# A change to a kernel

A Trainium2 kernel in raw Bass. Each change is traced through the code before it is run; then its result is given, and at the end why.

## The inputs

From the reference program:

~~~python
D_MODEL = 1024
BATCH = 1
SEQ = 256
DEPTH = 2
N_MIXERS = 3
D_PLE = 256
NORM_EPS = 1e-6
Q_BLOCK = 128
NEG_INF = -1e30
MLA_HEADS = 16
MLA_Q_RANK = 384
MLA_KV_RANK = 256
MLA_NOPE = 64
MLA_ROPE = 32
MLA_V = 64
ROPE_THETA = 10000.0
DIL_PATTERNS = ((128, 1), (512, 4), (2048, 16))
DIL_GROUPS = len(DIL_PATTERNS)
DIL_HEADS = 16
DIL_HEAD_DIM = 64
REL_BUCKETS = 32
REL_MAX_DIST = 2048
FOX_HEADS = 16
FOX_HEAD_DIM = 64
D_FF = -(-8 * D_MODEL // (3 * 256)) * 256
HEAD_DIM = 64
N_MIX_HEADS = D_MODEL // HEAD_DIM
CONV_WIDTH = D_MODEL // 4
CONV_GROUPS = CONV_WIDTH // HEAD_DIM
RET_HEADS = (N_MIX_HEADS - CONV_GROUPS) // 2
MOBA_HEADS = N_MIX_HEADS - CONV_GROUPS - RET_HEADS
RET_WIDTH = RET_HEADS * HEAD_DIM
MOBA_WIDTH = MOBA_HEADS * HEAD_DIM
IN_COLS = 4 * RET_WIDTH + 3 * MOBA_WIDTH + 3 * CONV_WIDTH
CONV_K = 3
RET_CHUNK = 128
MOBA_BLOCK = 256
MOBA_TOPK = 3
MOBA_Q_CHUNK = 16
REL_MAX_DIST_2 = 128
ROPE_BASE = 10000.0
DN_ALPHA = (2.0 * DEPTH) ** 0.25
def setup_inputs(seed=0):
    out = dict(first_inputs(seed))
    for name, value in second_inputs(seed + 1).items():
        if name != "x":
            out[name + "_2"] = value
    return out
def setup_inputs(seed=0):
    import zlib
    import numpy as np
    out = dict(_drawn_inputs(seed))
    spreads = {}
    factors = {'rel_bias_2': 4.709}
    for name, (base, spread) in spreads.items():
        noise = np.random.default_rng([zlib.crc32(name.encode()), seed]).standard_normal(out[name].shape)
        drawn = base * np.exp(spread * noise) if base else spread * noise
        out[name] = jnp.asarray(drawn.astype(out[name].dtype))
    for name, factor in factors.items():
        out[name] = (out[name] * factor).astype(out[name].dtype)
    return out
~~~

## The kernel

This version passes the check below. Parts that the changes do not touch are left out, as marked.

~~~python
from contextlib import ExitStack, contextmanager
import math
import numpy as np
import concourse.bass as bass
from concourse import mybir
F32 = mybir.dt.float32
F32R = mybir.dt.float32r
I32 = mybir.dt.int32
BF16 = mybir.dt.bfloat16
ALU = mybir.AluOpType
ACT = mybir.ActivationFunctionType
AX = mybir.AxisListType
P = 128
SEQ = 256
TB = SEQ // P
D = 1024
KT = D // P
D_FF = 2816
# ... lines 19 to 27 stand in the diff
MLA_A = MLA_Q + MLA_KV + ROPE
MLA_HD = NOPE + ROPE
MLA_GROUP = 4
MLA_STEPS = 16 // MLA_GROUP
DIL = ((128, 1), (512, 4), (2048, 16))
NG = len(DIL)
PAIRS = 8
HD = 64
RH = 6
RW = RH * HD
BUCKETS = 32
CAUSAL_W = P + 2 * P
SPAN = 3 * P
NEG = -1e30
RMS_EPS, LN_EPS = 1e-6, 1e-5
ALPHA = 4.0 ** 0.25
MLA_WIDTHS = (3 * MLA_GROUP * MLA_HD, 2 * MLA_GROUP * NOPE, 2 * MLA_GROUP * MLA_V)
DIL_WIDTHS = (W, W, W, 3 * 384, 3 * 384, 2 * 384)
PROJ_N, FFN_OUT_N = KT // 2, FT // 2
TAIL1 = PROJ_N + FT + FFN_OUT_N + PROJ_N + 1
TAIL2 = PROJ_N + FT + FFN_OUT_N
MIX2_WIDTHS = (W,) * 9 + (3 * 384, 3 * 384, 2 * 384) + (W,) * 3
STAGES = (
    ("w_mla_a", 1, (W, W, W)),
    ("w_mla_heads", MLA_STEPS, MLA_WIDTHS),
    ("w_tail0", TAIL1 // GROUP, (W,) * GROUP),
    ("w_dil", PAIRS, DIL_WIDTHS),
    ("w_tail1", TAIL1 // GROUP, (W,) * GROUP),
    ("w_mix2", 1, MIX2_WIDTHS),
    ("w_tail2", TAIL2 // GROUP, (W,) * GROUP), ("w_tail2b", 1, (W,) * (TAIL2 % GROUP)),
    ("w_mix3", 1, MIX2_WIDTHS),
    ("w_tail3", TAIL2 // GROUP, (W,) * GROUP), ("w_tail3b", 1, (W,) * (TAIL2 % GROUP)),
)
CHUNKS = sum(n * len(ws) for _, n, ws in STAGES)
C_MLA_A = 0
C_MLA = 3
C_TAIL0 = C_MLA + MLA_STEPS * 3
C_DIL = C_TAIL0 + TAIL1
C_TAIL1 = C_DIL + PAIRS * 6
C_L2 = C_TAIL1 + TAIL1
C_L3 = C_L2 + len(MIX2_WIDTHS) + TAIL2
FIRST = (C_TAIL0, C_TAIL1, C_L2 + len(MIX2_WIDTHS), C_L3 + len(MIX2_WIDTHS))
C_WO = FIRST
C_IN = tuple(c + PROJ_N for c in FIRST)
C_OUT = tuple(c + FT for c in C_IN)
C_GATE = tuple(c + FFN_OUT_N for c in C_OUT[:2])
C_PROJ = tuple(c + PROJ_N for c in C_GATE)
C_MIX = (C_MLA_A, C_DIL, C_L2, C_L3)
TURN_TILES = (8, 5, 8, 8, 8, 8, 8, 8, 3, 8, 8, 3, 8)
(T_MLA, T_MLA_C, T_FFN0, T_PLE0, T_DIL, T_FFN1, T_PLE1,
 T_MIX2, T_RET2, T_FFN2, T_MIX3, T_RET3, T_FFN3) = range(len(TURN_TILES))
T_FFN = (T_FFN0, T_FFN1, T_FFN2, T_FFN3)
TURN_HALVES = tuple((n + 3) // 4 for n in TURN_TILES)
TURN_BANKS = tuple(TB * n for n in TURN_HALVES)
BANKS_BEFORE = tuple(sum(TURN_BANKS[:t]) for t in range(len(TURN_TILES)))
TURN_AT = {T_MLA_C: (0, 1, 2, 7), T_PLE0: (2, 3, 4, 5), T_FFN0: (7, 0, 1, 2), T_DIL: (0, 1, 2, 3), T_FFN1: (5, 6, 7, 2), T_MIX2: (0, 1, 2, 3),
           T_FFN2: (4, 5, 2, 3), T_FFN3: (4, 5, 2, 3),
           T_RET2: (6, 7), T_RET3: (6, 7)}
Y_AT = {("wo", 0): (3, 5), ("wo", 1): (0, 3), ("out", 0): (0, 6)}
# ... lines 87 to 97 stand in the diff
def turn_at(t):
    return TURN_AT.get(t, (4, 5, 6, 7))
def turn_parts(t, tb):
    for k in range(TURN_HALVES[t]):
        b = tb * TURN_HALVES[t] + k
        yield b, turn_at(t)[b], range(4 * k, min(4 * k + 4, TURN_TILES[t]))
def y_at(name, l):
    return Y_AT.get((name, l), (0, 2))
def y_chunk(name, l):
    return {"wo": lambda: C_WO[l] + PROJ_N, "out": lambda: C_OUT[l] + FFN_OUT_N, "proj": lambda: C_PROJ[l] + 1}[name]() - 1
def rows_of(t):
    return TB * (t - T_FFN0)
def build(nc, x, pT, positions, inv_freq, gain_fm, gain_rows, onehot, rel_table, rel_table_2, causal, decay,
          ret_cos, ret_sin, ffn_conv, mix_conv, identity, weights, out):
    heads_all = NG * 16 + RH
    bias_rows = nc.dram_tensor("bias_rows", [heads_all, SPAN], F32, kind="Internal").ap()
    bias_tiles = nc.dram_tensor("bias_tiles", [heads_all, P, 2 * P], F32, kind="Internal").ap()
    ctx = ExitStack()
    with ctx:
        def sb(name, shape, dt=F32, at=ctx):
            return at.enter_context(nc.sbuf_tensor(name, shape, dt))
        def sem(name):
            return ctx.enter_context(nc.semaphore(name))
        with ExitStack() as part:
            raw = sb("raw", [P, SLOTS, W], F32, part)
        w_lo = sb("w_lo", [P, SLOTS, W], F32R)
        w_hi = sb("w_hi", [P, SLOTS, W], F32R)
        h = sb("h", [P, TB, D])
        t1 = sb("t1", [P, TB, D])
        xt_hi = sb("xt_hi", [P, KT, SEQ], F32R)
        xt_lo = sb("xt_lo", [P, KT, SEQ], F32R)
        ot_hi = sb("ot_hi", [P, KT, SEQ], F32R)
        ot_lo = sb("ot_lo", [P, KT, SEQ], F32R)
        p_raw = sb("p_raw", [P, 2, 2, SEQ])
        gbuf = sb("gbuf", [P, 2, D])
        ident = sb("ident", [P, P])
        mask = sb("mask", [P, CAUSAL_W])
        gains = sb("gains", [P, len(GAINED), KT])
        fconv = sb("fconv", [P, 2, FT, 3])
        mconv = sb("mconv", [P, 2, 2, 3])
        rcos = sb("rcos", [P, TB, HD // 2])
# ... lines 139 to 159 left out
        with ExitStack() as part:
            ht_hi = sb("ht_hi", [P, FT, SEQ], F32R, part)
            ht_lo = sb("ht_lo", [P, FT, SEQ], F32R, part)
# ... lines 163 to 202 left out
        psum = ctx.enter_context(nc.psum_tensor("psum", [P, 8, BANK], F32))
# ... lines 204 to 213 left out
        landed = [sem(f"landed{s}") for s in range(SLOTS)]
        hi_split = sem("hi_split")
        lo_split = sem("lo_split")
        chunk_used = sem("chunk_used")
# ... lines 218 to 234 left out
        rows_copied = sem("rows_copied")
# ... lines 236 to 238 left out
        r_turned = sem("r_turned")
# ... lines 240 to 312 left out
        def _(sp):
            def load_x(tb):
                sp.dma_start(h[:, tb, :], x[tb * P:(tb + 1) * P, :]).then_inc(x_in[tb], 16)
            def stream(name, i, u, c):
                width = STAGE_WIDTHS[name][u]
                off = sum(STAGE_WIDTHS[name][:u])
                if c >= SLOTS:
                    sp.wait_ge(chunk_used, c - SLOTS + 1)
                src = weights[name][i, :, off:off + width]
                sp.dma_start(raw[:, c % SLOTS, 0:width], src).then_inc(landed[c % SLOTS], 16)
# ... lines 323 to 349 left out
        def _(pool):
            for c, width in enumerate(WIDTHS):
                s = c % SLOTS
                pool.wait_ge(hi_split, c + 1)
                nc.gpsimd.tensor_tensor(w_lo[:, s, 0:width], raw[:, s, 0:width], w_hi[:, s, 0:width].bitcast(F32),
                                        ALU.subtract).then_inc(lo_split, 1)
        @block.tensor
        def _(pe):
            def mm(dst, lhsT, rhs, start, stop):
                return nc.tensor.matmul(dst, lhsT, rhs, start=start, stop=stop)
            def split_x(dst, x_hi, x_lo, hi, lo, start, stop):
                mm(dst, x_hi, hi, start, False)
                mm(dst, x_hi, lo, False, False)
                return mm(dst, x_lo, hi, False, stop)
            def split_w(dst, hi, lo, x_hi, x_lo, start, stop):
                mm(dst, hi, x_hi, start, False)
                mm(dst, hi, x_lo, False, False)
                return mm(dst, lo, x_hi, False, stop)
            def chunk(c, cols):
                pe.wait_ge(lo_split, c + 1)
                s = c % SLOTS
                n = W // cols
                return (w_hi[:, s, 0:n * cols].rearrange("p (k n) -> p k n", n=cols),
                        w_lo[:, s, 0:n * cols].rearrange("p (k n) -> p k n", n=cols))
            def arrive(t, tb, kt):
                if t is not None and kt % 4 == 0:
                    pe.wait_ge(xt_ready, BANKS_BEFORE[t] + tb * TURN_HALVES[t] + kt // 4 + 1)
            def rows_product(c, cols, kts, lhs, banks, first, last, t=None):
                hi, lo = chunk(c, cols)
                for tb in range(TB):
                    tok = slice(tb * P, (tb + 1) * P)
                    for j, kt in enumerate(kts):
                        arrive(t, tb, kt)
                        ins = split_x(banks[tb], lhs[0][:, kt, tok], lhs[1][:, kt, tok], hi[:, j, :], lo[:, j, :],
                                      first and j == 0, last and j == len(kts) - 1)
                ins.then_inc(chunk_used, 1)
            def begin(t, cs, cols, part):
                last = len(cs) - 1
                views = []
                for k, c in enumerate(cs):
                    if k == last:
                        turn_block(t, 1)
                    views.append(chunk(c, cols))
# ... lines 393 to 399 stand in the diff
                    firsts, bank = ROWS_AT[t][0], ROWS_AT[t][tb][k]
                    if tb == 1 and bank in firsts:
                        pe.wait_ge(rows_copied, TB * BEGUN_BEFORE[t] + firsts.index(bank) + 1)
                    for kt in range(KT):
                        arrive(t, tb, kt)
                        ins = split_x(psum[:, bank, 0:2 * P], xt_hi[:, kt, tok], xt_lo[:, kt, tok],
                                      hi[:, kt, :], lo[:, kt, :], kt == 0, kt == KT - 1)
                    ins.then_inc(chunk_used if tb == 1 else rows_made, 1)
                views = []
                for k in range(held):
                    if k == held - 1:
# ... lines 411 to 419 stand in the diff
                            at = half * SEQ + tb * P
# ... lines 421 to 427 stand in the diff
                    f = slice(half * P, (half + 1) * P)
                    for kt in range(KT):
                        ins = split_w(psum[:, bank, half * SEQ:(half + 1) * SEQ], hi[:, kt, f], lo[:, kt, f],
                                      xt_hi[:, kt, :], xt_lo[:, kt, :], kt == 0, kt == KT - 1)
                ins.then_inc(chunk_used, 1)
            def wide_chunk(c, m, n, lhs, at, down=False):
                hi, lo = chunk(c + m, D)
                for tb in range(TB):
                    ins = wide_block(tb, m, hi, lo, n, lhs, at, down)
                ins.then_inc(chunk_used, 1)
            def wide_block(tb, m, hi, lo, n, lhs, at, down=False, midway=None):
                tok = slice(tb * P, (tb + 1) * P)
                dst = [psum[:, at[tb] + nb, :] for nb in range(2)]
                col = [slice(nb * BANK, (nb + 1) * BANK) for nb in range(2)]
                for j in range(2):
                    if midway is not None and j == 1:
                        midway()
                    start, stop = m + j == 0, m == n - 1 and j == 1
                    kt = 2 * (n - 1 - m if down else m) + j
                    a_hi, a_lo = lhs[0][:, kt, tok], lhs[1][:, kt, tok]
                    for nb in range(2):
                        mm(dst[nb], a_hi, hi[:, j, col[nb]], start, False)
                    for nb in range(2):
                        mm(dst[nb], a_hi, lo[:, j, col[nb]], False, False)
                    for nb in range(2):
                        ins = mm(dst[nb], a_lo, hi[:, j, col[nb]], False, stop)
                return ins
            def wide_end(c, n, lhs, at, then, late, down=False, ready=lambda k: None):
                first = n - HOLD
                views = []
                for k in range(HOLD):
                    views.append(chunk(c + first + k, D))
                    ready(k)
                    ins = wide_block(0, first + k, *views[k], n, lhs, at, down)
                ins.then_inc(y0_ready, 1)
                for k, view in enumerate(views):
                    if k == HOLD - 1 and then is not None:
                        turn_early = lambda: turn_block(then, 0)
                        if not late:
                            turn_early()
                        ins = wide_block(1, first + k, *view, n, lhs, at, down, turn_early if late else None)
                    else:
                        ins = wide_block(1, first + k, *view, n, lhs, at, down)
                    ins.then_inc(chunk_used, 1)
            def turn_block(t, tb, src=h):
                pe.wait_ge(rows_ready, rows_of(t) + tb + 1)
                turn_tiles(t, tb, src)
            def turn_tiles(t, tb, src):
                for b, bank, kts in turn_parts(t, tb):
                    for n, kt in enumerate(kts):
                        ins = nc.tensor.transpose(psum[:, bank, n * P:(n + 1) * P], src[:, tb, kt * P:(kt + 1) * P], ident[:, :])
                    ins.then_inc(turned, 1)
            def turn_r(count, t):
                pe.wait_ge(r_ready, count)
                for tb in range(TB):
                    ins = mm(psum[:, R_AT[t], tb * P:(tb + 1) * P], rstd[:, tb:tb + 1].to_broadcast([P, P]), ident[:, :], True, True)
                ins.then_inc(r_turned, 1)
# ... lines 485 to 497 stand in the diff
                pe.wait_ge(hidden_ready, l * FT + FT)
                wide_end(C_OUT[l], FFN_OUT_N, (ht_hi, ht_lo), y_at("out", l), (T_PLE0, T_PLE1, T_MIX3, None)[l], l >= 2)
            ot = (ot_hi, ot_lo)
            def wo(l, m):
                wide_chunk(C_WO[l], m, PROJ_N, ot, y_at("wo", l), l >= 2)
            def wo_part(l, m):
                hi, lo = chunk(C_WO[l] + m, D)
                return lambda tb, midway=None: wide_block(tb, m, hi, lo, PROJ_N, ot, y_at("wo", l), False, midway)
            def ple(l, t, then):
                gate_at, proj_at = (0, 2), (4, 6)
                def gate_part(m, hi, lo, tb):
                    arrive(t, tb, 0)
                    arrive(t, tb, 4)
                    return wide_block(tb, m, hi, lo, PROJ_N, xt, gate_at)
                begin(t, range(C_GATE[l], C_GATE[l] + 3), D, gate_part)
                gate3 = chunk(C_GATE[l] + 3, D)
                wide_block(0, 3, *gate3, PROJ_N, xt, gate_at).then_inc(gate0_ready, 1)
                pe.wait_ge(p_ready, l + 1)
                proj = chunk(C_PROJ[l], D)
                wide_block(0, 0, *proj, 1, ot, proj_at).then_inc(y0_ready, 1)
                wide_block(1, 3, *gate3, PROJ_N, xt, gate_at).then_inc(chunk_used, 1)
                turn_block(then, 0)
                wide_block(1, 0, *proj, 1, ot, proj_at).then_inc(chunk_used, 1)
            pe.wait_ge(ident_in, 16)
            for tb in range(TB):
                pe.wait_ge(x_in[tb], 16)
                turn_tiles(T_MLA, tb, h)
            for half in range(2):
                rows_product(half, BANK, range(4 * half, 4 * half + 4), xt,
                             [psum[:, 0, :], psum[:, 2, :]], half == 0, half == 1, T_MLA)
            rows_product(2, MLA_A - BANK, range(KT), xt,
                         [psum[:, 1, 0:MLA_A - BANK], psum[:, 3, 0:MLA_A - BANK]], True, True)
            pe.wait_ge(a_copied, TB)
            for tb in range(TB):
                turn_tiles(T_MLA_C, tb, a_rows)
            gq, gk = MLA_GROUP * MLA_HD, MLA_GROUP * NOPE
            def mla_gemm(at, t=None):
                c = C_MLA + 3 * at
                rows_product(c, gq, range(3), xt, [psum[:, 3, 0:gq], psum[:, 4, 0:gq]], True, True, t)
                if t is not None:
# ... lines 538 to 623 left out
            wo3(1, lambda: turn_block(T_FFN0, 0)).then_inc(chunk_used, 1)
            ffn(0)
            ple(0, T_PLE0, T_DIL)
            def d_tiles(u, pair):
# ... lines 628 to 631 left out
                tiles_product(C_DIL + 6 * pair + u, u % 2)
            def d_values(n, pair):
# ... lines 634 to 636 left out
                rows_product(C_DIL + 6 * pair + 3 + n, 3 * P, kts, xt, [psum[:, 3, 0:3 * P], psum[:, 4, 0:3 * P]],
# ... lines 638 to 644 left out
                for g in range(NG):
                    q, k = dqk[rows, par, g, 0, :], dqk[rows, par, g, 1, :]
                    mm(psum[:, 5, g * P:(g + 1) * P], q[:, 0:P], k[:, 0:P], True, True)
                    ins = mm(flat[:, 6 * BANK + g * SEQ:6 * BANK + (g + 1) * SEQ], q[:, P:SEQ], k[:, :], True, True)
                ins.then_inc(d_scored, 1)
            def d_turn(pair, hh):
                pe.wait_ge(d_exped, 4 * pair + 2 * hh + 2)
                for j in range(3 * NG):
                    ins = nc.tensor.transpose(flat[:, 5 * BANK + j * P:5 * BANK + (j + 1) * P],
                                              prob1[:, j * P:(j + 1) * P], ident[:, :])
                ins.then_inc(d_turned, 1)
            def d_values_sum(pair, par):
                pe.wait_ge(d_pt, 2 * pair + 2)
                pe.wait_ge(d_copied, pair + 1)
                if pair > 0:
                    pe.wait_ge(d_ready, pair)
                pe.wait_ge(d_inverted, 2 * pair + 2)
                for qb in range(2):
                    spread(2, SEQ + qb * P, qb, 0)
                for g in range(NG):
                    for hh in range(2):
                        rows = slice(64 * hh, 64 * hh + 64)
                        mm(psum[rows, 2, 0:P], dv[:, par, 0, g, hh, :], probT1[:, hh, g, :], g == 0, g == NG - 1)
                for g in range(NG):
                    for kb in range(2):
                        for hh in range(2):
                            rows = slice(64 * hh, 64 * hh + 64)
                            ins = mm(psum[rows, 2, P:SEQ], dv[:, par, kb, g, hh, :], probT1[:, hh, NG + 2 * g + kb, :],
                                     g == 0 and kb == 0, g == NG - 1 and kb == 1)
                ins.then_inc(d_summed, 1)
            def d_step(pair):
                par, nxt = pair % 2, pair + 1
                d_scores(pair, par, 0)
                d_tiles(0, nxt)
                d_turn(pair, 0)
                d_tiles(1, nxt)
                d_scores(pair, par, 1)
                d_tiles(2, nxt)
                d_turn(pair, 1)
                d_values(0, nxt)
# ... lines 685 to 692 stand in the diff
            for pair in range(PAIRS - 1):
                d_step(pair)
            last = PAIRS - 1
            d_scores(last, 1, 0)
            pe.wait_ge(d_ready, 2)
            pe.wait_ge(d_copied, PAIRS)
            wo(1, 0)
            d_turn(last, 0)
            pe.wait_ge(d_ready, 4)
            wo1 = wo_part(1, 1)
            wo1(0)
            d_scores(last, 1, 1)
            pe.wait_ge(d_ready, 6)
            wo2 = wo_part(1, 2)
            wo2(0)
            d_turn(last, 1)
            wo1(1).then_inc(chunk_used, 1)
            d_values_sum(last, 1)
            pe.wait_ge(d_ready, PAIRS)
            wo3 = wo_part(1, 3)
            wo3(0).then_inc(y0_ready, 1)
            wo2(1).then_inc(chunk_used, 1)
            wo3(1, lambda: turn_block(T_FFN1, 0)).then_inc(chunk_used, 1)
            ffn(1)
            ple(1, T_PLE1, T_MIX2)
            for l in (2, 3):
                n = l - 2
                c = C_MIX[l]
                t = (T_MIX2, T_MIX3)[n]
                def mix_bank(b, tb):
                    return psum[:, b % 2 + 2 * tb, :]
                def mix_part(k, hi, lo, tb):
                    b, half = divmod(k, 2)
                    arrive(t, tb, 4 * half)
                    tok = slice(tb * P, (tb + 1) * P)
                    for j in range(4):
                        kt = 4 * half + j
                        ins = split_x(mix_bank(b, tb), xt_hi[:, kt, tok], xt_lo[:, kt, tok], hi[:, j, :], lo[:, j, :],
                                      kt == 0, kt == KT - 1)
                    return ins
# ... lines 733 to 811 left out
        @block.scalar
        def _(act):
            def hi_part(c):
                s = c % SLOTS
                act.wait_ge(landed[s], 16 * (c // SLOTS + 1))
                width = WIDTHS[c]
                nc.scalar.activation(w_hi[:, s, 0:width], raw[:, s, 0:width], ACT.Copy).then_inc(hi_split, 1)
            begun = [0]
            def ahead(c, lead=2):
                while begun[0] < min(c + lead + 1, CHUNKS):
                    hi_part(begun[0])
                    begun[0] += 1
            def turn_hi_block(t, dst, tb):
                tok = slice(tb * P, (tb + 1) * P)
                for b, at, kts in turn_parts(t, tb):
                    act.wait_ge(turned, BANKS_BEFORE[t] + b + 1)
                    for n, kt in enumerate(kts):
                        src = psum[:, at, n * P:(n + 1) * P]
                        if t in GAINED:
                            ins = nc.scalar.activation(dst[:, kt, tok], src, ACT.Copy, scale=table_of(gains, GAINED, t, kt))
                    if t not in GAINED:
                        ins = nc.scalar.activation(dst[:, kts.start:kts.stop, tok],
                                                   psum[:, at, 0:len(kts) * P].rearrange("p (k t) -> p k t", t=P), ACT.Copy)
                    ins.then_inc(turned_hi, 1)
            def squares(tb, src, col, n=D, at=0):
                return nc.scalar.activation(unused[tb][:, at:at + src.shape[-1]], src, ACT.Square, scale=n ** -0.5,
                                            accum_out=stat[:, col:col + 1])
            def h_squares(tb):
                squares(tb, h[:, tb, :], 2 * TB + tb).then_inc(h_squared, 1)
            def y_squares(y, tb):
                if tb == 0:
                    act.wait_ge(y0_ready, YS.index(y) + 1)
                else:
                    act.wait_ge(chunk_used, y_chunk(*y) + 1)
                rows = y_rows(y, tb)
                for half in range(2):
                    squares(tb, rows[:, half * BANK:(half + 1) * BANK], 2 * tb + half, at=half * BANK).then_inc(squared, 1)
            def border(t, y, c, normed):
                held = BEGUN.get(t, 0)
                for tb in range(TB):
                    if y is not None:
# ... lines 853 to 860 stand in the diff
                        act.wait_ge(rows_ready, rows_of(t) + tb + 1)
                        h_squares(tb)
                ahead(c + 1, LEAD)
                copy_rows(t, 0, range(max(held - 2, 0), held))
                ahead(c + 2, LEAD)
                copy_rows(t, 1, range(held))
            def copy_rows(t, tb, ks):
                for k in ks:
                    if tb == 0:
                        act.wait_ge(rows_made, BEGUN_BEFORE[t] + k + 1)
                    else:
                        act.wait_ge(chunk_used, FIRST_OF[t] + k + 1)
                    nc.scalar.activation(first_rows[:, k, tb, :], psum[:, ROWS_AT[t][tb][k], 0:2 * P],
                                         ACT.Copy).then_inc(rows_copied, 1)
            def load_gain(row, slot):
                act.dma_start(gbuf[:, slot, :], gain_rows[row:row + 1, :].to_broadcast([P, D])).then_inc(g_in[slot], 16)
            def ffn(l):
                func = ACT.Silu if l < 2 else ACT.Gelu
                ahead(C_IN[l], LEAD)
                for u in range(FT):
                    act.wait_ge(conv_ready, l * FT + u + 1)
                    nc.scalar.activation(gate[:, u % LANES, :], conv[:, u % LANES, :], func).then_inc(gate_ready, 1)
                    ahead(C_IN[l] + u + 1, LEAD)
                if l < 2:
                    nc.scalar.activation(ot_hi[:, 0:2, :], p_raw[:, l], ACT.Copy).then_inc(p_hi_ready, 1)
                else:
                    load_norm(2 * (l - 2) + 1)
                for m in range(1, FFN_OUT_N - 1):
                    ahead(C_OUT[l] + m, LEAD)
                last = C_OUT[l] + FFN_OUT_N - 1
                if l < 2:
                    border((T_PLE0, T_PLE1)[l], ("out", l), last, False)
                elif l == 2:
                    border(T_MIX3, None, last, False)
            def load_norm(count):
                act.wait_ge(rows_ready, rows_of((T_FFN2, T_MIX3, T_FFN3)[count - 1]) + TB)
                for slot in range(2):
                    load_gain(4 + 2 * count + slot, slot)
            def ple(l, then):
                for m in range(PROJ_N):
                    ahead(C_GATE[l] + m, LEAD)
# ... lines 902 to 908 left out
                border(then, None, C_PROJ[l], then == T_DIL)
            ahead(-2)
# ... lines 911 to 913 left out
            ahead(-1)
# ... lines 915 to 917 left out
            ahead(0)
            load_gain(0, 0)
            load_gain(1, 1)
            for c in range(1, 3):
                ahead(c)
# ... lines 923 to 940 left out
            def mla_heads(at, between=None, after=None):
                c = C_MLA + 3 * at
                ahead(c)
# ... lines 944 to 964 left out
                ahead(c + 1)
# ... lines 966 to 995 left out
            ahead(C_MLA + 2)
# ... lines 997 to 1003 left out
            ahead(C_MLA + 5)
# ... lines 1005 to 1008 left out
            for step in range(1, MLA_STEPS - 1):
# ... lines 1010 to 1012 left out
                ahead(C_MLA + 3 * step + 5)
                mla_out(step)
            last = MLA_STEPS - 1
            ahead(C_WO[0])
            mla_exp(last)
            ahead(C_WO[0] + 1)
            mla_pT(last)
            ahead(C_WO[0] + 1, LEAD)
            mla_out(last)
            ahead(C_WO[0] + 2, LEAD)
            border(T_FFN0, ("wo", 0), C_WO[0] + 3, True)
            load_gain(2, 0)
            ffn(0)
            ple(0, T_DIL)
# ... lines 1027 to 1035 left out
            def d_chunk(u, pair):
                ahead(C_DIL + 6 * pair + u)
            def d_copy(pair):
                par = pair % 2
                act.wait_ge(chunk_used, C_DIL + 6 * pair + 6)
# ... lines 1041 to 1059 left out
                d_chunk(0, nxt)
                d_exp(pair, 0)
                d_chunk(1, nxt)
                d_pcopy(pair, 0)
                d_chunk(2, nxt)
                d_exp(pair, 1)
                d_chunk(3, nxt)
                d_pcopy(pair, 1)
                d_chunk(4, nxt)
                d_out(pair)
                d_chunk(5, nxt)
                d_copy(nxt)
            act.wait_ge(tiles_stored, 16)
            load_dbias(0, 0)
            for u in range(6):
                d_chunk(u, 0)
            act.wait_ge(r_ready, 3)
            d_copy(0)
            for pair in range(PAIRS - 1):
                d_step(pair)
            last = PAIRS - 1
            d_exp(last, 0)
            ahead(C_WO[1])
            d_pcopy(last, 0)
            ahead(C_WO[1] + 1)
            d_exp(last, 1)
            d_pcopy(last, 1)
            ahead(C_WO[1] + 1, LEAD)
            d_out(last)
            ahead(C_WO[1] + 2, LEAD)
            border(T_FFN1, ("wo", 1), C_WO[1] + 3, True)
            load_gain(4, 0)
            ffn(1)
            ple(1, T_MIX2)
            load_gain(5, 1)
            for l in (2, 3):
                n = l - 2
                c = C_MIX[l]
                act.wait_ge(rows_ready, rows_of((T_MIX2, T_MIX3)[n]) + TB)
                m_src = bias_tiles[NG * 16:, :, :].rearrange("h q k -> q h k")
                act.dma_start(mbias[:, :, near], m_src[:, :, P:2 * P]).then_inc(mbias_in, 16)
# ... lines 1101 to 1108 stand in the diff
                        src = psum[:, b % 2 + 2 * tb, :]
                        if b < 2:
                            ins = nc.scalar.activation(ret[:, tb, b * BANK:(b + 1) * BANK], src, ACT.Copy)
                        else:
                            nc.scalar.activation(ret[:, tb, 2 * BANK:3 * RW], src[:, 0:split], ACT.Copy)
# ... lines 1114 to 1140 stand in the diff
                nc.scalar.activation(probT2[:, 16:18, :].rearrange("p j q -> p (j q)"), psum[:, 1, 0:SEQ],
                                     ACT.Copy).then_inc(m_pt, 1)
                nc.scalar.activation(probT2[:, 0:16, :].rearrange("p j q -> p (j q)"), flat[:, 4 * BANK:],
                                     ACT.Copy).then_inc(m_pt, 1)
                act.wait_ge(ret_centered, n + 1)
                nc.scalar.activation(t1[:, :, RW:2 * RW], psum[:, 2:4, 0:RW], ACT.Square).then_inc(ret_squared, 1)
                ahead(c + 14, LEAD)
                if n == 1:
                    load_norm(2)
                act.wait_ge(m_summed, n + 1)
                nc.scalar.activation(ot_hi[:, 3:6, :].rearrange("p j t -> p (j t)"), flat[:, 4 * BANK:4 * BANK + 3 * SEQ],
                                     ACT.Copy).then_inc(m_hi, 1)
                ahead(C_WO[l], LEAD)
                for tb in range(TB):
                    turn_hi_block((T_RET2, T_RET3)[n], ot_hi, tb)
                for m in range(1, PROJ_N - 1):
                    ahead(C_WO[l] + m, LEAD)
                border(T_FFN[l], None, C_WO[l] + PROJ_N - 1, False)
                ffn(l)
        @block.vector
        def _(dve):
            v = nc.vector
            steps = [0, None, 0]
            def step(ins):
                steps[0] += 1
                ins.then_inc(dve_step, 1)
                dve.wait_ge(dve_step, steps[0] if steps[1] is None else steps[0] + steps[1] * steps[2])
            @contextmanager
            def loop(n, per):
                begin = steps[0]
                with dve.Fori(0, n) as i:
                    steps[1:] = [i, per]
                    yield i
                assert steps[0] - begin == per, (steps[0] - begin, per)
                steps[0] = begin + per * n
                steps[1:] = [None, 0]
            def rsqrt_begin(rounds):
                for a, y, half, w in rounds:
                    v.tensor_scalar(half, a, -0.5, None, ALU.mult)
                    ins = v.tensor_scalar(w.bitcast(I32), a.bitcast(I32), 1, None, ALU.logical_shift_right)
                step(ins)
# ... lines 1182 to 1212 left out
            def r_rows(rb, count, t):
                dve.wait_ge(r_turned, count)
                step(v.tensor_copy(rb[:, :], psum[:, R_AT[t], 0:SEQ]))
# ... lines 1216 to 1257 left out
            def ffn(l):
                def tile(u, i):
                    bank = psum[:, FFN_AT[l] + u % LANES, :]
                    j = u if i is None else u + LANES + LANES * i
                    if i is None and j < BEGUN[T_FFN[l]]:
                        dve.wait_ge(rows_turned, BEGUN_BEFORE[T_FFN[l]] + j + 1)
                    else:
                        dve.wait_ge(chunk_used, C_IN[l] + j + 1)
# ... lines 1266 to 1276 left out
                    dve.wait_ge(gate_ready, l * FT + j + 1)
# ... lines 1278 to 1283 left out
                full = FT // LANES
# ... lines 1285 to 1289 left out
                for u in range(full * LANES, FT):
# ... lines 1291 to 1294 left out
            def ple(l, then):
                for tb in range(TB):
# ... lines 1297 to 1301 left out
                    turn_lo_block(then, xt_hi, xt_lo, tb)
# ... lines 1303 to 1407 left out
            add_rms_y(("wo", 0), 0, 1, T_FFN0)
            rms_r()
            r_rows(rb_ffn, 1, T_FFN0)
            ffn(0)
            add_rms_y(("out", 0), 1, 1, T_PLE0)
            ple(0, T_DIL)
            rms_r()
            r_rows(rb_dil, 2, T_DIL)
            def d_qk(u, par, pair, begun=False):
                if begun:
                    dve.wait_ge(rows_turned, BEGUN_BEFORE[T_DIL] + u + 1)
                else:
                    dve.wait_ge(chunk_used, C_DIL + 6 * pair + u + 1)
                v.tensor_tensor(dqk[:, par, u], psum[:, u % 2, :].rearrange("p (a t) -> p a t", a=2),
                                rb_dil[:, :].unsqueeze(1).to_broadcast([P, 2, SEQ]), ALU.mult).then_inc(dqk_copied, 1)
            def d_step(pair, par, loads, ahead=True):
                dve.wait_ge(dbias_in[par], 16 * 4 * loads)
                for hh in range(2):
# ... lines 1426 to 1434 left out
                    if ahead:
# ... lines 1436 to 1444 left out
            for u in range(NG):
                d_qk(u, 0, 0, u < BEGUN[T_DIL])
# ... lines 1447 to 1451 left out
            add_rms_y(("wo", 1), 0, 2, T_FFN1)
            rms_r()
            r_rows(rb_ffn, 3, T_FFN1)
            ffn(1)
            add_rms_y(("out", 1), 1, 2, T_PLE1)
            ple(1, T_MIX2)
            for l in (2, 3):
# ... lines 1459 to 1535 left out
                layer_norm(("out", l), 4 + 2 * n, T_MIX3 if l == 2 else None)
# ... lines 1537 to 1588 left out
def pack(a):
# ... lines 1590 to 1600 left out
    rounds = lambda chunks: [chunks[i:i + GROUP] for i in range(0, len(chunks) // GROUP * GROUP, GROUP)]
    for l, w_o in ((0, a["mla_w_o"][0]), (1, a["dil_w_o"][0])):
        out[f"w_tail{l}"] = rounds(wide(w_o) + paired(a["ffn_w_in"][l], FT, 0, D_FF) + wide(a["ffn_w_out"][l])
                                   + wide(a["ple_w_gate"][l]) + wide(a["ple_w_proj"][l]))
    wd = a["dil_w_qkv"][0]
    steps = []
    for i in range(PAIRS):
        at = lambda g, kind: (3 * g + kind) * D + i * P
        vcols = np.concatenate([np.arange(at(g, 2), at(g, 2) + P) for g in range(NG)])
        steps.append([paired(wd, 1, at(g, 0), at(g, 1))[0] for g in range(NG)] + by_three(wd, vcols))
    out["w_dil"] = steps
    for l in (2, 3):
        w = a["w_in_2"][l - 2]
        mq, cb = 4 * RW, 7 * RW
        chunks = [tile(w, range(4 * hf, 4 * hf + 4), slice(b * BANK, (b + 1) * BANK)) for b in range(3) for hf in range(2)]
        chunks += paired(w, 3, mq, mq + RW) + by_three(w, slice(mq + 2 * RW, mq + 3 * RW))
        chunks += [tile(w, range(0, KT), slice(cb + b * 2 * P, cb + (b + 1) * 2 * P)) for b in (1, 2, 0)]
        out[f"w_mix{l}"] = [chunks]
        rest = wide(a["w_out_2"][l - 2])[::-1] + paired(a["w_up_2"][l - 2], FT, 0, D_FF) + wide(a["w_down_2"][l - 2])
        out[f"w_tail{l}"] = rounds(rest)
        out[f"w_tail{l}b"] = [rest[len(rest) // GROUP * GROUP:]]
    return {name: np.stack([np.concatenate(it, axis=1) for it in its]) for name, its in out.items()}
def kernel(**inputs):
    import concourse.bacc as bacc
    from concourse.bass_utils import run_bass_kernel_spmd
    a = {name: np.asarray(v) for name, v in inputs.items()}
    feat = lambda g: g.reshape(-1, P).T
    ones = np.ones((P, KT), np.float32)
    norm_g = a["norm_g"]
    c_gain = np.concatenate([feat(a["mla_q_norm"][0]), feat(a["mla_kv_norm"][0]), ones[:, 0:3]], axis=1)
    by_turn = {T_MLA: feat(norm_g[0, 0]), T_MLA_C: c_gain, T_FFN0: feat(norm_g[0, 2]),
               T_DIL: feat(norm_g[1, 0]), T_FFN1: feat(norm_g[1, 2])}
    arrays = constants()
    arrays["x"] = a["x"][0]
    arrays["pT"] = np.ascontiguousarray(a["p"][:, 0].transpose(0, 2, 1).reshape(2, 2, P, SEQ).transpose(2, 0, 1, 3))
    arrays["positions"] = np.ascontiguousarray(a["positions"][0].reshape(TB, P).T)
    arrays["gain_fm"] = np.stack([by_turn[t] for t in GAINED], axis=1)
    arrays["gain_rows"] = np.stack([norm_g[0, 1], norm_g[0, 3], norm_g[1, 1], norm_g[1, 3]] + [
        a[n][l] for l in range(2) for n in ("ln1_g_2", "ln1_b_2", "ln2_g_2", "ln2_b_2")])
    arrays["rel_table"] = a["rel_bias"]
    arrays["rel_table_2"] = a["rel_bias_2"]
# ... lines 1642 to 1648 stand in the diff
    streams = {name: dram(name, v) for name, v in weights.items()}
    out = nc.dram_tensor("out", [SEQ, D], F32, kind="ExternalOutput").ap()
    build(nc, weights=streams, out=out, **aps)
    got = run_bass_kernel_spmd(nc, [{**arrays, **weights}], core_ids=[0])
    return got.results[0]["out"].reshape(1, SEQ, D)
~~~

## The check

Each version is built for the chip and then run in the instruction-level simulator with its race detector on. The run must end, and the outputs must be finite and agree with the reference within bounds. A version can fail by a data race, a semaphore race, a deadlock, NaN or inf, wrong values, a read of memory that it has not written, or a refusal by the build. The simulator fills memory that was never written with NaN and refuses most reads of bytes that still belong to an earlier tile. The race detector takes semaphore waits and drains, with what follows from them, as order. Queue order serves between TensorE's matmuls and transposes, except in the row-tile case below; on another engine it does not order a compute instruction's write after an earlier compute instruction's read, whatever the distance. It also counts as data races, when nothing orders them, two engines on one PSUM bank and 32-partition quadrant, reads included; two matmuls from different row tiles of one tiling mode into one bank and quadrant; and two Pool instructions in which different Q7 cores both read or both write the same 16 partitions, the cores being counted from each operand's start partition. A wait on an engine's compute instruction covers its earlier compute instructions. Most reads of SBUF or PSUM bytes last written under another tensor's name are refused, padding included.

## Change 1, to the kernel above

~~~diff
--- before.py
+++ after.py
@@ -19,9 +19,9 @@
 FT = D_FF // P
 BANK = 512
 W = 2048
-SLOTS = 5
+SLOTS = 6
 GROUP = 6
-LEAD = 3
+LEAD = 4
 HOLD = 3
 LANES = 4
 MLA_Q, MLA_KV, NOPE, ROPE, MLA_V = 384, 256, 64, 32, 64
@@ -87,11 +87,10 @@
 FFN_AT = (2, 4, 4, 4)
 ROWS_AT = {T_FFN0: ((3, 4, 7), (5, 6, 0)), T_DIL: ((4, 5), (6, 7)), T_FFN1: ((0, 1, 5), (4, 3, 0)),
            T_FFN2: ((0, 1, 6, 7), (4, 5, 0, 1)), T_FFN3: ((0, 1, 6, 7), (4, 5, 0, 1))}
-FOUR_BEGUN = (T_MIX2, T_FFN2, T_MIX3, T_FFN3)
 BEGUN = {t: len(at[0]) for t, at in ROWS_AT.items()}
 BEGUN_BEFORE = {t: sum(BEGUN[u] for u in ROWS_AT if u < t) for t in ROWS_AT}
 FIRST_OF = {T_FFN0: C_IN[0], T_DIL: C_DIL, T_FFN1: C_IN[1], T_FFN2: C_IN[2], T_FFN3: C_IN[3]}
-R_AT = {T_FFN0: 7, T_DIL: 7, T_FFN1: 0}
+R_AT = {T_FFN0: 7, T_DIL: 5, T_FFN1: 1}
 BIAS_AT = (0, 1, 2, 7)
 GAINED = (T_MLA, T_MLA_C, T_FFN0, T_DIL, T_FFN1)
 YS = (("wo", 0), ("out", 0), ("proj", 0), ("wo", 1), ("out", 1), ("proj", 1), ("wo", 2), ("out", 2), ("wo", 3), ("out", 3))
@@ -393,7 +392,7 @@
                     part(k, *views[k], 0)
                 for k, view in enumerate(views):
                     part(k, *view, 1).then_inc(chunk_used, 1)
-            def begin_tiles(t, c, bank0):
+            def begin_tiles(t, c, bank0, then):
                 held = BEGUN[t]
                 def part(k, hi, lo, tb):
                     tok = slice(tb * P, (tb + 1) * P)
@@ -411,9 +410,7 @@
                         turn_block(t, 1)
                     views.append(chunk(c + k, 2 * P))
                     part(k, *views[k], 0)
-                for k in range(held):
-                    part(k, *views[k], 1)
-                for k in range(held):
+                def turn_back(k):
                     pe.wait_ge(rows_copied, TB * BEGUN_BEFORE[t] + held + k + 1)
                     for half in range(2):
                         for tb in range(TB):
@@ -421,7 +418,12 @@
                             ins = nc.tensor.transpose(psum[:, bank0 + k, at:at + P],
                                                       first_rows[:, k, tb, half * P:(half + 1) * P], ident[:, :])
                     ins.then_inc(rows_turned, 1)
-                return held
+                for k in range(held):
+                    part(k, *views[k], 1)
+                    if k > 0:
+                        turn_back(k - 1)
+                then()
+                turn_back(held - 1)
             def tiles_product(c, bank):
                 hi, lo = chunk(c, 2 * P)
                 for half in range(2):
@@ -485,13 +487,18 @@
             xt = (xt_hi, xt_lo)
             def ffn(l):
                 t = T_FFN[l]
-                held = begin_tiles(t, C_IN[l], FFN_AT[l])
-                if l < 2:
-                    turn_r((2, 4)[l], t)
-                for u in range(held, FT):
+                held = BEGUN[t]
+                def hidden_tile(u):
                     if u >= LANES:
                         pe.wait_ge(hidden_ready, l * FT + u - LANES + 1)
                     tiles_product(C_IN[l] + u, FFN_AT[l] + u % LANES)
+                def then():
+                    if l < 2:
+                        turn_r((2, 4)[l], t)
+                    hidden_tile(held)
+                begin_tiles(t, C_IN[l], FFN_AT[l], then)
+                for u in range(held + 1, FT):
+                    hidden_tile(u)
                 for m in range(FFN_OUT_N - HOLD):
                     pe.wait_ge(hidden_ready, l * FT + 2 * m + 2)
                     wide_chunk(C_OUT[l], m, FFN_OUT_N, (ht_hi, ht_lo), y_at("out", l))
@@ -685,8 +692,7 @@
                 d_values_sum(pair, par)
                 d_values(1, nxt)
                 d_values(2, nxt)
-            begin_tiles(T_DIL, C_DIL, 0)
-            turn_r(3, T_DIL)
+            begin_tiles(T_DIL, C_DIL, 0, lambda: turn_r(3, T_DIL))
             d_tiles(2, 0)
             for n in range(3):
                 d_values(n, 0)
@@ -853,8 +859,6 @@
                         y_squares(y, tb)
                     if tb == 1:
                         ahead(c, LEAD)
-                        if t in FOUR_BEGUN:
-                            ahead(c + 1, LEAD)
                         copy_rows(t, 0, range(held - 2))
                     turn_hi_block(t, xt_hi, tb)
                     if normed:
@@ -1101,8 +1105,8 @@
                 act.dma_start(mbias[:, :, far], m_src).then_inc(mbias_in, 16)
                 act.dma_start(dec[:, :, :], decay).then_inc(dec_in, 16)
                 for b in range(3):
-                    ahead(c + 2 * b)
-                    ahead(c + 2 * b + 1)
+                    ahead(c + 2 * b, LEAD - 1)
+                    ahead(c + 2 * b + 1, LEAD - 1)
                     act.wait_ge(chunk_used, c + 2 * b + 2)
                     split = 3 * RW - 2 * BANK
                     for tb in range(TB):
@@ -1114,27 +1118,27 @@
                             ins = nc.scalar.activation(ret[:, tb, 3 * RW:], src[:, split:], ACT.Silu)
                     ins.then_inc(ret_copied, 1)
                 for b in range(3):
-                    ahead(c + 6 + b)
+                    ahead(c + 6 + b, LEAD - 1)
                     act.wait_ge(chunk_used, c + 7 + b)
                     ins = nc.scalar.activation(mqk[:, b].rearrange("p a t -> p (a t)"), psum[:, 5 + b, :], ACT.Copy)
                 ins.then_inc(mqk_copied, 1)
-                ahead(c + 9)
+                ahead(c + 9, LEAD - 1)
                 act.wait_ge(ret_turned, n + 1)
                 nc.scalar.activation(rqk[:, :, :].rearrange("p f t -> p (f t)"), flat[:, 2 * BANK:2 * BANK + RH * SEQ],
                                      ACT.Copy).then_inc(rqk_ready, 1)
-                ahead(c + 10)
-                ahead(c + 11)
+                ahead(c + 10, LEAD - 1)
+                ahead(c + 11, LEAD - 1)
                 act.wait_ge(chunk_used, c + 12)
                 for tb in range(TB):
                     ins = nc.scalar.activation(mvr[:, tb, :, :].rearrange("p h d -> p (h d)"), psum[:, tb, 0:RW], ACT.Copy)
                 ins.then_inc(mv_copied, 1)
-                ahead(c + 12)
+                ahead(c + 12, LEAD - 1)
                 act.wait_ge(m_maxed, n + 1)
                 for m in range(2 * RH):
                     part = sc2[:, m % RH, near if m < RH else far]
                     ins = nc.scalar.activation(part, part, ACT.Exp, bias=nmax[:, m:m + 1], accum_out=rsum[:, m:m + 1])
                 ins.then_inc(m_exped, 1)
-                ahead(c + 13)
+                ahead(c + 13, LEAD - 1)
                 act.wait_ge(chunk_used, c + 14)
                 nc.scalar.activation(cv[:, 1].rearrange("p f t -> p (f t)"), psum[:, 1, :], ACT.Copy).then_inc(cv_copied, 1)
                 act.wait_ge(m_turned, n + 1)
@@ -1642,7 +1646,8 @@
     arrays["ffn_conv"] = np.ascontiguousarray(a["ffn_conv_w_2"].reshape(2, 3, FT, P).transpose(3, 0, 2, 1))
     arrays["mix_conv"] = np.ascontiguousarray(a["conv_w_2"].reshape(2, 3, 2, P).transpose(3, 0, 2, 1))
     weights = pack(a)
-    nc = bacc.Bacc("TRN2", target_bir_lowering=False, num_devices=1)
+    nc = bacc.Bacc("TRN2", target_bir_lowering=False, num_devices=1,
+                   dynamic_dma_scratch_size=1024)
     def dram(name, array):
         return nc.dram_tensor(name, list(array.shape), mybir.dt.from_np(array.dtype), kind="ExternalInput").ap()
     aps = {name: dram(name, v) for name, v in arrays.items()}
~~~

### Trace

1. The hunks in order.
 - `SLOTS` 5→6 and `LEAD` 3→4: `raw`, `w_lo`, `w_hi`, `landed`, and the `chunk_used` threshold in `stream`.
 - `FOUR_BEGUN` goes. `R_AT` becomes 5 for T_DIL and 1 for T_FFN1: PSUM banks.
 - `begin_tiles` takes `then`. `turn_back(k-1)` runs after `part(k, .., 1)`, then `then()`, then the last `turn_back`: banks `bank0 + k`, `rows_copied`, `rows_turned`.
 - `ffn` on TensorE: `turn_r` and tile `held` run inside `then`.
 - T_DIL: `turn_r(3, T_DIL)` moves before the last turn back.
 - `border` loses its extra `ahead(c + 1, LEAD)`.
 - The mixer's `ahead` calls take `LEAD - 1` = 3.
 - `dynamic_dma_scratch_size=1024`.

2. Space. A slot is 2048 × 4 = 8192 bytes per partition. `raw` is entered in a stack that closes before `w_lo`, so they appear to share bytes. Growth is then two slots, 16384 bytes. The Trainium skill's SBUF page gives 224 KiB active less 16 KiB of descriptor scratch. Cutting scratch to 1024 bytes returns 15360, a net growth of 1024 bytes. The printed large tensors are 48+48+8+8+16+16+4+8+0.5+1.5+44 = 202 KiB, under 223. The rest is left out, so the total cannot be formed. The printed Pool body issues only `tensor_tensor`, and SP and ACT issue the printed DMAs, which need no software ring. Setup lines 240 to 312 are left out.

3. Slot reuse. The load of chunk c waits `chunk_used >= c - 5`, so chunk c-6, last user of slot c % 6, is finished. For c=6 that is 1, for c=7 it is 2. ACT waits `landed[s] >= 16 * (c // 6 + 1)`: 16 for c=5, 32 for c=6. Each slot has its own semaphore, and a next load on it waits for PE use of the chunk before. `w_hi` writes follow `landed`, hence PE's use. Pool's in-place write follows `hi_split`. Closed.

4. Can ACT block on a chunk that PE cannot free? `ahead(c, LEAD)` reaches c+4, whose load needs `chunk_used >= c-1`. Formerly it reached c+3, needing `c+3-5+1 = c-1`. The same. The mixer reaches c+3 and needs c-2; formerly c+2, also c-2. Calls keeping lead 2 reach the same chunk with a looser need. SP's own waits between streams (lines 323 to 349) are left out.

5. The removed `FOUR_BEGUN` line. Four held chunks need c+1 to c+4 before `copy_rows`. Now `ahead(c, 4)` reaches c+4 alone, needing c-1 where it used to need c. Later `ahead(c+1)` reaches c+5 (needs c) and `ahead(c+2)` c+6 (needs c+1), both met by the previous phase's last chunk. T_MIX2 and T_MIX3 have `held = 0`, so the copy ranges are empty.

6. Count for a turn back. ACT copies all tb 0 rows first, then tb 1. `turn_back(k)` waits `2*BEGUN_BEFORE + held + k + 1`, so tb 0 is all copied and tb 1 through k. The copy of tb 1 row k waits `chunk_used >= FIRST_OF + k + 1`, given by `part(k, 1)`, already issued. No cycle.

7. Do early turn backs overwrite live rows?
 - FFN0: tb 0 (3,4,7), tb 1 (5,6,0), bank0 2. Turn back 0 writes bank 2, a turn bank of tb 1; `arrive(t, 1, kt)` in `part(0, 1)` waited for both of its blocks. Turn back 1 writes 3 (tb 0, copied). `turn_r` writes 7 (copied). Tile 3 writes 5, tb 1 row 0, covered by turn back 1's wait. Turn back 2 writes 4.
 - DIL: (4,5), (6,7), bank0 0. Turn back 0 writes 0, R writes 5, last writes 1.
 - FFN1: (0,1,5), (4,3,0), bank0 4. Turn back 0 writes 4, tb 1 row 0, waited for. Turn back 1 writes 5, copied. R writes 1, tile 3 writes 7, last writes 6.
 - FFN2/3: (0,1,6,7), (4,5,0,1), bank0 4. Turn backs write 4 (row 0 copied), 5 (row 1 copied), 6, and 7 last. Parts 2 and 3 of tb 1 write 0 and 1, never a turned bank.

8. Why R moved: collisions. While `then` runs, ACT may be copying the last tb 1 row: bank 0 (FFN0), 7 (DIL), 0 (FFN1). R sits in 7, 5, 1, and DVE's `r_rows` reads through the same `R_AT`. The Trainium skill's PSUM page makes even two engines' reads of one bank and quadrant collide; the old 7 and 0 would have met that, the new banks do not. In FFN2/3 ACT reads bank 1 while tile 4 writes bank 4.

9. Next writers of the R banks. DIL bank 5 goes to `d_scores`, which consumes `dqk`. DVE makes `dqk` after `step(v.tensor_copy(rb...))`, and the old bank 7 was overwritten by the same scores. Its exact wait is left out. FFN1 bank 1 goes to `y_at("out", 1)` after `hidden_ready`, which DVE raises past `r_rows`.

10. Can `turn_r` stall before the last turn back? It needs `r_ready`. DVE runs `rms_r()` and `r_rows` before `ffn` or `d_qk`, so before any `rows_turned` wait. ACT's squares come inside `border`'s tb loop. No cycle.

11. Tile `held`. For held 3, u=3 < 4, so no wait; chunk c+4 is split. For held 4, u=4 waits `hidden_ready >= l*22 + 1` before turn back 3. Does tile 0 need turn back 3? DVE's tile 0 waits `rows_turned >= BEGUN_BEFORE + 1`, and three have been issued. ACT leaves `border` because `part(3, 1)` raised `chunk_used`, then serves `gate_ready`. The printed `tile` later waits `gate_ready >= l*FT + j + 1`, apparently for its own j, so tile 0 finishes by itself. A skew of three tiles would close a cycle; lines 1266 to 1294 are partly left out, and no printed line shows such skew. Chunk c+5, which tile 4 needs, was begun by `ahead(c+1, LEAD)`.

12. Accumulation. Every turn back goes to a bank whose previous group has ended, and parts start at kt 0 with `start`. `chunk_used` still rises in chunk order: parts, then tile `held`, then later tiles. `tile` for j ≥ held waits `C_IN + j + 1`, unchanged.

13. Weighing. No printed fault is found. The riskiest new access is tile 4's write of bank 4 ahead of turn back 3, with its `hidden_ready` wait. Bytes are protected by that wait, and progress by `dve.wait_ge(rows_turned, BEGUN_BEFORE[T_FFN[l]] + j + 1)`, which for j=0 needs only the first turn back. Leftover risk lies in the unseen DVE ordering and the unseen space total. The forecast is a pass.

Verdict before the run: it passes the check (chance of passing: 80 in 100).

### Result

The version passed the check. It also gave the right result on a Trainium2 chip.

## Why change 1 passed

A near version failed with a data race:

~~~text
PsumBankConflict: PSUM bank conflict (core 0): Activation READ(psum) and the earlier PE WRITE(psum) both use PSUM bank 7, partitions 0-31, and nothing orders them: the earlier instruction is PE instruction #2218 and engine Activation is only synchronized with PE instructions through #2212.
Prior Instruction I-3477 :  PE Matmult out=[dt.float32@psum_set+3712:[[4096, 128], [1, 128]]] in=[dt.float32@ident_set:[[128, 128], [1, 128]], dt.float32@rstd_set+1:[[12, 128], [0, 128]]] start_tensor_calc=True stop_tensor_calc=True tile_size=(128, 128) tile_position=(0, 0)  update:S[r_turned]++1
[cut]
~~~

From that version to this one:

~~~diff
--- before.py
+++ after.py
@@ -91,5 +91,5 @@
 BEGUN_BEFORE = {t: sum(BEGUN[u] for u in ROWS_AT if u < t) for t in ROWS_AT}
 FIRST_OF = {T_FFN0: C_IN[0], T_DIL: C_DIL, T_FFN1: C_IN[1], T_FFN2: C_IN[2], T_FFN3: C_IN[3]}
-R_AT = {T_FFN0: 7, T_DIL: 7, T_FFN1: 0}
+R_AT = {T_FFN0: 7, T_DIL: 5, T_FFN1: 1}
 BIAS_AT = (0, 1, 2, 7)
 GAINED = (T_MLA, T_MLA_C, T_FFN0, T_DIL, T_FFN1)
~~~

The change lets `turn_r` run before the last `turn_back`, when nothing has waited for ACT's copy of the last tb 1 row. For T_DIL, `ROWS_AT` puts that row in bank 7 and held is 2. `turn_back(0)` waits only for tb 1 row 0, then `turn_r(3, T_DIL)` writes.

The near version kept `T_DIL: 7`. Its message names a PE write at `psum_set+3712`, which is 7 × 512 + 128: the tb = 1 half of the R product in bank 7. The Activation read is likely `copy_rows` of that row. ACT is ordered only through #2212, which fits the last matmul of `part(1, .., 1)`; four transposes and two R products then end at #2218.

Here `R_AT` gives 5 for T_DIL, a tb 0 row. The wait `TB * BEGUN_BEFORE[t] + held + k + 1` exceeds the tb 0 copies, so bank 5 is already read. T_FFN1 had the same overlap in bank 0 and now uses bank 1, also a copied tb 0 row. T_FFN0 keeps 7, since its last tb 1 row is in bank 0. Before the change every turn back, including the last wait, came ahead of `turn_r`; that protected the old banks. The deciding rule comes from the PSUM skill page and the message: two engines on one bank and quadrant need an order.

The trace in hindsight. The forecast was right. Step 8 decided it: R in 7, 5, 1 against last tb 1 rows in 0, 7, 0, with step 7 showing that the new banks were already copied.

Step 5 is false in "Four held chunks need c+1 to c+4 before `copy_rows`": the first call is `range(held - 2)`, rows 0 and 1, which need only chunks c+1 and c+2.

Step 2's total, step 9's exact wait and step 11's "apparently for its own j" rested on left-out lines. The result settles that the build finds space and that tile `held` does not deadlock. The checker found no race in bank 5's reuse; the chip run shows only the right result there.

To carry over. When a PSUM write is moved ahead of a wait, list which banks the other engine may still be reading at the new place, and check that the write's bank was covered by an earlier wait, separately for each phase that has its own bank table.
